# A change to a kernel

A Trainium2 kernel in raw Bass. Each change is traced through the code before it is run; then its result is given, and at the end why.

## The inputs

From the reference program:

~~~python
D_MODEL = 1024
BATCH = 1
SEQ = 512
DEPTH = 4
CHUNK = 64
N_MIXERS = 3
EPS = 1e-6
N_FOX = (DEPTH + 2) // 3
N_S5 = (DEPTH + 1) // 3
N_POOL = DEPTH // 3
FOX_HEADS = 16
FOX_HEAD_DIM = D_MODEL // FOX_HEADS
Q_BLOCK = 128
FOX_IN = 3 * D_MODEL + FOX_HEADS
FORGET_BIAS_CENTER = 3.0
S5_GROUP = 16
S5_GROUPS = D_MODEL // S5_GROUP
S5_STATE = 64
S5_DT_MIN = 1e-3
S5_DT_MAX = 1e-1
POOL_WINDOWS = (2, 4, 8, 16)
POOL_GROUPS = len(POOL_WINDOWS)
POOL_WIDTH = D_MODEL // POOL_GROUPS
D_FF = -(-8 * D_MODEL // (3 * 256)) * 256
F32 = jnp.float32
DEPTH_2 = 2
MLA_HEADS = 8
QK_NOPE_DIM = 64
QK_ROPE_DIM = 32
V_HEAD_DIM = 64
Q_LORA_RANK = 256
KV_LORA_RANK = 128
QK_HEAD_DIM = QK_NOPE_DIM + QK_ROPE_DIM
D_ATTN = MLA_HEADS * V_HEAD_DIM
ROPE_THETA = 10000.0
SSD_HEADS = 8
SSD_HEAD_DIM = 64
SSD_GROUPS = 2
SSD_STATE = 128
CONV_WIDTH = 4
CHUNK_2 = 128
D_SSD = SSD_HEADS * SSD_HEAD_DIM
D_CONV = D_SSD + 2 * SSD_GROUPS * SSD_STATE
D_MIX = D_ATTN + D_SSD
N_MOD = 6
def setup_inputs(seed=0):
    out = dict(first_inputs(seed))
    for name, value in second_inputs(seed + 1).items():
        if name != "x":
            out[name + "_2"] = value
    return out
def setup_inputs(seed=0):
    import zlib
    import numpy as np
    out = dict(_drawn_inputs(seed))
    spreads = {}
    factors = {'s5_a_re': 8.0,
     'pool_b': 8.0,
     'norm2_w_2': 2.722,
     'b_ada_2': 3.353,
     'q_a_norm_w_2': 8.0,
     'kv_a_norm_w_2': 8.0,
     'q_nope_norm_w_2': 8.0,
     'q_pe_norm_w_2': 8.0,
     'k_nope_norm_w_2': 8.0,
     'k_pe_norm_w_2': 8.0,
     'conv_b_2': 8.0,
     'd_skip_2': 3.04,
     'ssd_norm_w_2': 3.938}
    for name, (base, spread) in spreads.items():
        noise = np.random.default_rng([zlib.crc32(name.encode()), seed]).standard_normal(out[name].shape)
        drawn = base * np.exp(spread * noise) if base else spread * noise
        out[name] = __import__('jax').numpy.asarray(drawn.astype(out[name].dtype))
    for name, factor in factors.items():
        out[name] = (out[name] * factor).astype(out[name].dtype)
    return out
~~~

## The kernel

This version passes the check below. Parts that the changes do not touch are left out, as marked.

~~~python
from contextlib import ExitStack, contextmanager
import numpy as np
import concourse.bass as bass
from concourse import mybir
F32 = mybir.dt.float32
F32R = mybir.dt.float32r
BF16 = mybir.dt.bfloat16
I32 = mybir.dt.int32
ALU = mybir.AluOpType
ACT = mybir.ActivationFunctionType
AX = mybir.AxisListType
P = 128
S = 512
ST = S // P
D = 1024
DK = D // P
FF = 2816
FK = FF // P
EPS = 1e-6
FH = 16
G5, N5, C5 = 64, 64, 16
WINDOWS = (2, 4, 8, 16)
MH = 8
NOPE, ROPE = 64, 32
QH = NOPE + ROPE
# ... lines 26 to 30 left out
BIG = -1e30
SLOT = DK * 512
FH_K = FK // 2
# ... lines 34 to 39 left out
        self.sem = sem
        self.done = 0
    def at(self, n):
        return n + self.done
SEMAPHORES = """
    diag_ready rms_spread ada_in ada_summed ada_done
    w_hi_ready prod_done hi_ready
    h_ready turned sp_y sp_u sp_e sp_ln c_ready v_taken exp_ready pt_ready o_taken max_ready p_turned pv_done
    cm_ready q_staged k_staged ck_done logits_ready logits_taken quad_taken diff_ready pooled pads_clear
    biased s5_rows s5_step s5_loaded s5_act bin_ready cin_ready bt_ready bu_taken x_ready ct_ready5 y_taken
    b_turned c_turned bu_ready y_ready angles second_loaded sines conv_ready acs_ready
    cb_ready acsT_ready xdtd_ready bt_ready2 st_ready am_ready decay_ready xdt_ready l_ready sc_ready
# ... lines 52 to 58 stand in the diff
    return not isinstance(n, int) or n > 0
class Chain:
    def __init__(self, sem):
        self.sem, self.base, self.k = sem, 0, 0
    def __call__(self, eng, ins):
        self.k += 1
        ins.then_inc(self.sem, 1)
        eng.wait_ge(self.sem, self.base + self.k)
    @contextmanager
    def loop(self, eng, n, per):
# ... lines 69 to 75 left out
    at, n = {}, 0
    for name, rows in (("mix", 32), ("ffn", 32), ("final", 8), ("s5_d", 8), ("pool_b", 8), ("pool_s", 8)):
        at[name] = n
# ... lines 79 to 81 left out
        at[name] = n
        n += rows
    for name, rows in (("q_a", 4), ("kv_a", 2), ("conv_b", 16), ("ssd_n", 8), ("conv_w", 64), ("c", 8)):
        at[name] = n
# ... lines 86 to 88 left out
def shape_constants():
    ident = np.eye(P)
    rot = np.zeros((P, P))
    for i in range(ROPE // 2):
        rot[NOPE + ROPE // 2 + i, NOPE + i] = -1
        rot[NOPE + i, NOPE + ROPE // 2 + i] = 1
    last = np.zeros((P, P))
    last[P - 1] = 1
    future = np.where(np.arange(P)[None, :] > np.arange(P)[:, None], BIG, 0)
    half = (np.arange(P)[:, None] // N5 == (np.arange(P)[None, :] % 32) // C5).astype(float)
    rc = np.stack([1 / np.minimum(np.arange(16) + 1, w) for w in WINDOWS]).reshape(1, 64) * np.ones((P, 1))
    inv = (1.0 / (np.float32(10000.0) ** (np.arange(0, ROPE, 2, dtype=np.float32) / np.float32(ROPE)))).astype(np.float32)
    invc = np.zeros((P, 1))
    invc[NOPE:QH, 0] = np.tile(inv, 2)
# ... lines 103 to 109 stand in the diff
        n += v.shape[1]
    return at, np.concatenate(list(parts.values()), axis=1).astype(np.float32)
CONST_AT, CONSTS = shape_constants()
SPREAD = np.zeros((32, 2 * MH, QH), np.float32)
for _n in range(2 * MH):
    SPREAD[2 * _n, _n, :NOPE] = 1
    SPREAD[2 * _n + 1, _n, NOPE:] = 1
SPREAD = SPREAD.reshape(32, -1)
class Machine:
    def __init__(self, nc, ctx, d):
        self.nc, self.d, self.ctx = nc, d, ctx
        def sb(name, shape, dt=F32):
            return ctx.enter_context(nc.sbuf_tensor(name, shape, dt))
        base = nc.sbuf_base
        base = ((base() if callable(base) else base) + 31) // 32 * 32
        sb("arena", [P, (2 * DK + FK) * S + 4 * HALF_SLOT])
        def at(name, floats, shape, dt=F32):
            return nc.alloc_sbuf_tensor_at(name, shape, dt, offset=base + 4 * floats)
        self.h = at("hT", 0, [P, DK, S])
        self.act = at("act", DK * S, [P, FK, S])
        self.misc = at("misc", (DK + FK) * S, [P, 18 * S])
        self.h_hi = at("h_hi", 0, [P, DK, S], F32R)
        self.h_lo = at("h_lo", DK * S, [P, DK, S], F32R)
        self.a_hi = at("a_hi", 2 * DK * S, [P, FH_K, S], F32R)
        self.a_lo = at("a_lo", (2 * DK + FH_K) * S, [P, FH_K, S], F32R)
# ... lines 135 to 141 stand in the diff
        self.std = sb("std", [P, S])
        self.rstd = sb("rstd", [P, S])
        self.consts = sb("consts", [P, CONSTS.shape[1]])
        self.cols = sb("cols", [P, 384])
        self.mean_w = sb("mean_w", [P, P])
        self.ones = sb("ones", [P, P])
        self.identb = sb("identb", [P, P], BF16)
        self.futureb = sb("futureb", [P, P], BF16)
        self.pastb = sb("pastb", [P, P], BF16)
        self.eps = sb("eps", [P, 1])
# ... lines 152 to 161 left out
        self.gather = self.c("gather")
        self.spread = sb("spread", [32, 16 * QH])
        self.rowmask = sb("rowmask", [P, 4])
        self.ones16 = sb("ones16", [FH, S])
        self.small = sb("small", [P, 512])
        self.wf = sb("wf", [P, 2, DK, FH])
        self.mod = sb("mod", [P, 2, 48])
        self.tok_v = self.act[:, 0:8, :].rearrange("p a s -> p (a s)").rearrange("p (t d) -> p t d", t=ST)
        self.tok_out = self.act[:, 8:16, :].rearrange("p a s -> p (a s)").rearrange("p (t d) -> p t d", t=ST)
        self.ps = ctx.enter_context(nc.psum_tensor("ps", [P, 8, S], F32))
        self.w_in = [ctx.enter_context(nc.semaphore(f"w_in{i}")) for i in range(2)]
        self.chunk_done = ctx.enter_context(nc.semaphore("chunk_done"))
        self.counts = {name: Count(ctx.enter_context(nc.semaphore(name))) for name in SEMAPHORES}
        self.sem = {name: c.sem for name, c in self.counts.items()}
        self.dve = Chain(ctx.enter_context(nc.semaphore("dve_chain")))
        self.acts = Chain(ctx.enter_context(nc.semaphore("act_chain")))
        self.pool = Chain(ctx.enter_context(nc.semaphore("pool_chain")))
    def c(self, name):
        a, b = CONST_AT[name]
        return self.consts[:, a:b]
# ... lines 182 to 185 left out
    def at(self, name, n):
        return n + self.counts[name].done
    def loads(self, todo):
        def run(sp):
# ... lines 190 to 199 left out
    def load_one(self, sp, load, c0, j, slot, wait):
        aps = load(j, self.w[slot])
        if wait:
            sp.wait_ge(self.chunk_done, j + (c0 - 1))
        for dst, src in aps:
            sp.dma_start(dst, src).then_inc(self.w_in[slot], 32 // len(aps))
def finish(m, **totals):
    for name, n in totals.items():
        m.count(name).done += n
class Stage:
# ... lines 210 to 215 left out
    def vector(self, e): pass
    def scalar(self, e): pass
    def gpsimd(self, e): pass
    def end(self): pass
    def landed(self, pe, j, parity):
        if isinstance(j, int):
            pe.wait_ge(self.m.w_in[parity], 32 * ((self.c0 + j) // 2 + 1))
        else:
            i, u = j
            pe.wait_ge(self.m.w_in[parity], i * 32 + 32 * ((self.c0 + u) // 2 + 1))
# ... lines 226 to 241 left out
def val(j):
    return j if isinstance(j, int) else j[0] * 2 + j[1]
def par(j):
    return (j if isinstance(j, int) else j[1]) % 2
# ... lines 246 to 251 left out
            e.wait_ge(m.sem["sq_ready"], m.at("sq_ready", k + 1))
# ... lines 253 to 255 left out
            last.then_inc(m.sem["sq_used"], 1)
# ... lines 257 to 264 left out
                e.wait_ge(m.sem["sq_used"], m.at("sq_used", k - 1))
            nc.scalar.activation(m.sq[:, k % 2, :], m.x[:, k, :], ACT.Square).then_inc(m.sem["sq_ready"], 1)
        e.wait_ge(m.sem["sq_used"], m.at("sq_used", DK))
        nc.scalar.activation(m.rms[:], m.ps[:, 7, 0:ST], ACT.Sqrt, bias=m.eps[:, 0:1]).then_inc(m.sem["std_ready"], 1)
    def vector(self, e):
        m, nc = self.m, self.m.nc
        e.wait_ge(m.sem["std_ready"], m.at("std_ready", 1))
        m.dve(e, nc.vector.reciprocal(m.rms[:], m.rms[:]))
        for t in range(ST):
            nc.vector.tensor_scalar(m.diag[:, t, :], m.c("ident"), m.rms[:, t:t + 1], None, ALU.mult).then_inc(m.sem["diag_ready"], 1)
        e.wait_ge(m.sem["rms_spread"], m.at("rms_spread", 1))
    def end(self):
        finish(self.m, sq_ready=DK, sq_used=DK, std_ready=1, diag_ready=ST, rms_spread=1)
# ... lines 278 to 285 left out
                e.wait_ge(m.sem["h_scaled"], m.at("h_scaled", k + 1))
# ... lines 287 to 289 left out
    def vector(self, e):
        m, nc = self.m, self.m.nc
        self.stats.vector(e)
        out = m.sem["h_scaled" if self.shift else "h_ready"]
        for k in range(DK):
            nc.vector.scalar_tensor_tensor(self.dst(k), m.x[:, k, :], self.gain(k), m.ps[:, 6, :], ALU.mult, ALU.mult).then_inc(out, 1)
    def dst(self, k):
        return self.m.h[:, k, :]
    def end(self):
        self.stats.end()
        finish(self.m, h_ready=DK)
        if self.shift:
            finish(self.m, h_scaled=DK)
class GateUp(Stage):
# ... lines 304 to 308 left out
        self.src = w.rearrange("(k p) n -> p k n", p=P)
# ... lines 310 to 312 left out
    def tensor(self, e):
        m, nc = self.m, self.m.nc
        h_ready, taken = m.count("h_ready"), m.count("pair_taken")
# ... lines 316 to 330 left out
    def scalar(self, e):
        m, nc = self.m, self.m.nc
        taken, half = m.count("pair_taken"), m.count("half_ready")
# ... lines 334 to 342 left out
    def vector(self, e):
        m, nc = self.m, self.m.nc
        taken, half = m.count("pair_taken"), m.count("half_ready")
# ... lines 346 to 357 left out
    def end(self):
        if self.norm:
            self.norm.end()
        finish(self.m, pair_taken=self.n, half_ready=self.n)
class Project(Stage):
    def __init__(self, m, w, src, gate=None, turn=None, tok=None):
        super().__init__(m)
        self.tok = tok if tok is not None else m.tok_out
        self.srcs, self.gate, self.turn = src, gate, turn
# ... lines 367 to 372 left out
    def tensor(self, e):
        m, nc = self.m, self.m.nc
        taken = m.count("out_taken")
        if self.turn:
            for k in range(self.turn):
# ... lines 378 to 380 left out
                    last = nc.tensor.transpose(m.ps[:, 4 + k % 4, t * P:(t + 1) * P], self.tok[:, t, k * P:(k + 1) * P], m.c("ident"))
                last.then_inc(m.sem["turned"], 1)
        def chunk(j):
            slot = (self.c0 + par(j)) % 2
            self.landed(e, j, slot)
            if not (isinstance(j, int) and j < 2):
                e.wait_ge(taken.sem, val(j) + (taken.done - 1))
# ... lines 388 to 393 left out
            last.then_inc(m.chunk_done, 1)
        pairs(e, self.n, 2, chunk)
    def vector(self, e):
        m, nc = self.m, self.m.nc
        taken = m.count("out_taken")
        for k in range(self.turn or 0):
            e.wait_ge(m.sem["turned"], m.at("turned", k + 1))
            nc.vector.tensor_copy(m.h[:, k, :], m.ps[:, 4 + k % 4, :]).then_inc(m.sem["h_ready"], 1)
        def chunk(j):
            e.wait_ge(m.chunk_done, val(j) + (self.c0 + 1))
# ... lines 404 to 407 left out
            last.then_inc(taken.sem, 1)
        for j in range(self.n):
            chunk(j)
    def end(self):
        finish(self.m, out_taken=self.n, h_ready=self.turn or 0, turned=self.turn or 0)
class Softplus:
    def __init__(self, m, y, a, b, out):
        self.m, self.y, self.a, self.b, self.out = m, y, a, b, out
    def scalar(self, e):
# ... lines 417 to 419 left out
        nc.scalar.activation(self.a, self.a, ACT.Exp, scale=-1.0).then_inc(m.sem["sp_e"], 1)
# ... lines 421 to 434 left out
    def end(self):
        finish(self.m, sp_y=1, sp_e=1, sp_u=1, sp_ln=1)
class FoxV(Stage):
# ... lines 438 to 446 left out
    def tensor(self, e):
        m, nc = self.m, self.m.nc
        self.norm.tensor(e)
        for j in range(2):
            slot = (self.c0 + j) % 2
# ... lines 452 to 454 left out
                e.wait_ge(m.sem["sp_y"], m.at("sp_y", 1))
            for k in range(DK):
                if j == 0:
                    e.wait_ge(m.sem["h_ready"], m.at("h_ready", k + 1))
                for t in range(ST):
                    last = nc.tensor.matmul(m.ps[:, 4 * j + t, :], m.h[:, k, t * P:(t + 1) * P], v[:, k, :], start=k == 0, stop=k == DK - 1)
# ... lines 461 to 471 stand in the diff
        for j in range(2):
            e.wait_ge(m.chunk_done, self.c0 + j + 1)
# ... lines 474 to 479 stand in the diff
        e.wait_ge(m.chunk_done, self.c0 + 1)
        nc.vector.tensor_scalar(self.sp.y, m.ps[0:FH, 4, :], m.small[0:FH, self.l:self.l + 1], -1.0, ALU.add, ALU.mult).then_inc(m.sem["sp_y"], 1)
# ... lines 482 to 493 stand in the diff
        if j >= lag:
            return p, j - lag
        return (p - 1 if isinstance(p, int) else (p[0], p[1] - 1)), j - lag + self.per
    def s(self, p, j):
        return val(p) * self.per + j
    def setup_views(self):
        m = self.m
        v = m.misc
        self.lg = [v[:, i * S:(i + 1) * S] for i in (8, 9)]
        self.pb = [v[:, i * S:(i + 1) * S] for i in (10, 11)]
        self.pt = [v[:, i * S:(i + 1) * S] for i in (12, 13)]
        self.nm = m.small[:, 100:104]
        self.rs = m.small[:, 104:108]
        self.ri = m.small[:, 108:110]
    def logits(self, e, p, j):
        m, nc, s, t = self.m, self.m.nc, self.s(p, j), j % ST
        if due(s - 1):
            e.wait_ge(m.sem[self.taken], m.at(self.taken, s - 1))
        q, k = self.q(p, j), self.k(p, j)
        nc.tensor.matmul(m.ps[:, 4 + j % 2, 0:(t + 1) * P], q[:, t * P:(t + 1) * P], k[:, 0:(t + 1) * P], start=True, stop=False)
        nc.tensor.matmul(m.ps[:, 4 + j % 2, t * P:(t + 1) * P], m.identb[:], m.futureb[:], start=False, stop=True).then_inc(m.sem["logits_ready"], 1)
    def turn(self, e, p, j):
        m, nc, s, t = self.m, self.m.nc, self.s(p, j), j % ST
        e.wait_ge(m.sem["exp_ready"], m.at("exp_ready", s + 1))
        if due(s):
            e.wait_ge(m.sem["pt_ready"], m.at("pt_ready", s))
        for b in range(t + 1):
            last = nc.tensor.transpose(m.ps[:, 6, b * P:(b + 1) * P], self.pb[j % 2][:, b * P:(b + 1) * P], m.c("ident"))
        last.then_inc(m.sem["p_turned"], 1)
    def times_v(self, e, p, j):
        m, nc, s, t = self.m, self.m.nc, self.s(p, j), j % ST
        e.wait_ge(m.sem["pt_ready"], m.at("pt_ready", s + 1))
        if due(s):
            e.wait_ge(m.sem["o_taken"], m.at("o_taken", s))
# ... lines 528 to 530 left out
        last.then_inc(m.sem["pv_done"], 1)
    def exp(self, e, p, j):
        m, nc, s, t = self.m, self.m.nc, self.s(p, j), j % ST
        n = (t + 1) * P
        e.wait_ge(m.sem["max_ready"], m.at("max_ready", s + 1))
        if due(s - 1):
            e.wait_ge(m.sem["p_turned"], m.at("p_turned", s - 1))
        last = nc.scalar.activation(self.pb[j % 2][:, 0:n], self.logit_src(j)[:, 0:n], ACT.Exp, bias=self.nm[:, j % 4:j % 4 + 1],
                                    scale=self.scale, accum_out=self.rs[:, j % 4:j % 4 + 1])
        last.then_inc(m.sem["exp_ready"], 1)
    def copy_turned(self, e, p, j):
        m, nc, s, t = self.m, self.m.nc, self.s(p, j), j % ST
        e.wait_ge(m.sem["p_turned"], m.at("p_turned", s + 1))
        if due(s - 1):
            e.wait_ge(m.sem["pv_done"], m.at("pv_done", s - 1))
        nc.scalar.activation(self.pt[j % 2][:, 0:(t + 1) * P], m.ps[:, 6, 0:(t + 1) * P], ACT.Copy).then_inc(m.sem["pt_ready"], 1)
    def output(self, e, p, j):
        m, nc, s, t = self.m, self.m.nc, self.s(p, j), j % ST
        e.wait_ge(m.sem["pv_done"], m.at("pv_done", s + 1))
        m.dve(e, nc.vector.reciprocal(self.ri[:, j % 2:j % 2 + 1], self.rs[:, j % 4:j % 4 + 1]))
        nc.vector.tensor_scalar(self.out(p, j), m.ps[:, 7, (j % 2) * 64:(j % 2) * 64 + 64], self.ri[:, j % 2:j % 2 + 1], None, ALU.mult).then_inc(m.sem["o_taken"], 1)
    def run(self, e, chain, per, now, later, prologue):
# ... lines 553 to 569 left out
                    unit((i, 1 + u))
        for p in range(1 + 2 * n2, self.units):
            unit(p)
        for j in range(max(lag for lag, _ in later)):
            for lag, piece in later:
                if j < lag:
                    piece(e, *self.prev(self.units, j, lag))
# ... lines 577 to 698 stand in the diff
        self.norm, self.dst = norm, dst
        self.n = w.shape[1] // 512
        self.wv = w.rearrange("(k p) n -> p k n", p=P)
    def load(self, j, slot):
        return [(slot[:, 0:DK * 512].rearrange("p (k n) -> p k n", k=DK), self.wv[:, :, bass.ds(j * 512, 512)])]
    def tensor(self, e):
        m, nc = self.m, self.m.nc
        self.norm.tensor(e)
        for j in range(self.n):
            slot = (self.c0 + j) % 2
# ... lines 709 to 717 left out
            last.then_inc(m.chunk_done, 1)
# ... lines 719 to 721 left out
    def copies(self, e):
        m, nc = self.m, self.m.nc
        for j in range(self.n):
            e.wait_ge(m.chunk_done, self.c0 + j + 1)
            nc.scalar.activation(self.dst(j), m.ps[:, 4 * (j % 2):4 * (j % 2) + 4, :], ACT.Copy).then_inc(m.sem["quad_taken"], 1)
    def vector(self, e):
        self.norm.vector(e)
    def end(self):
        self.norm.end()
        finish(self.m, quad_taken=self.n)
class PoolMix(Stage):
# ... lines 733 to 738 left out
    def gpsimd(self, e):
        m = self.m
        m.nc.gpsimd.memset(m.misc[:, 0:4 * 544], 0.0).then_inc(m.sem["pads_clear"], 1)
    def tensor(self, e):
# ... lines 743 to 754 left out
        last.then_inc(m.chunk_done, 1)
    def scalar(self, e):
        m, nc = self.m, self.m.nc
        self.norm.scalar(e)
        for o in range(DK):
            if o < DK - 1:
                e.wait_ge(m.sem["pooled"], m.at("pooled", o + 1))
            else:
                e.wait_ge(m.chunk_done, self.c0 + 1)
            nc.scalar.activation(m.act[:, 8 + o, :], m.ps[:, o, :], ACT.Identity, bias=m.col("pool_b", o)).then_inc(m.sem["biased"], 1)
    def vector(self, e):
# ... lines 766 to 768 left out
        e.wait_ge(m.sem["pads_clear"], m.at("pads_clear", 1))
        bufs = [m.misc[:, i * 1088:(i + 1) * 1088].rearrange("p (a n) -> p a n", a=2) for i in range(2)]
        for g, w in enumerate(WINDOWS):
# ... lines 772 to 781 left out
            m.dve(e, nc.vector.tensor_tensor(dst[:, :, 0:16], a[:, :, 16:32], m.c("rc")[:, 16 * g:16 * g + 16].rearrange("p (a n) -> p a n", a=1).broadcast_to([P, 2, 16]), ALU.mult))
            nc.vector.scalar_tensor_tensor(dst[:, :, 16:512], a[:, :, 32:528], 1.0 / w, hg[:, :, 16:512], ALU.mult, ALU.subtract)
            nc.vector.tensor_tensor(dst[:, :, 0:16], dst[:, :, 0:16], hg[:, :, 0:16], ALU.subtract).then_inc(m.sem["diff_ready"], 1)
# ... lines 785 to 789 left out
    def end(self):
        self.norm.end()
        finish(self.m, pads_clear=1, diff_ready=4, pooled=DK - 1, biased=DK)
# ... lines 793 to 800 left out
    def vector(self, e): pass
    def end(self):
        finish(self.m, h_ready=DK)
def s5_buffers(m):
    v = {}
    at = 0
# ... lines 807 to 813 left out
class S5Prepare(Stage):
# ... lines 815 to 826 left out
    def tensor(self, e):
# ... lines 828 to 830 left out
        src = (b["a0"][0:32, 0:128], b["a0"][0:32, 128:256], b["a1"][0:32, 0:128])
        for i in range(3):
            last = nc.tensor.transpose(m.ps[:, 5, 32 * i:32 * i + 32], src[i], m.c("ident")[0:32, 0:32])
        last.then_inc(m.sem["turned"], 1)
# ... lines 835 to 858 left out
        e.wait_ge(m.sem["turned"], m.at("turned", 1))
# ... lines 860 to 866 left out
        for part in TURN_PARTS:
# ... lines 868 to 913 left out
    def end(self):
        finish(self.m, s5_loaded=16 * 7, s5_rows=1, turned=1, s5_step=2, s5_act=2)
# ... lines 916 to 928 left out
    def vector(self, e):
        self.prepare.rows(e)
        self.norm.vector(e)
        self.prepare.vector(e)
    def end(self):
        super().end()
        self.prepare.end()
class S5Scan(Stage):
# ... lines 937 to 945 left out
                last = nc.tensor.transpose(m.ps[:, 6, i * P:(i + 1) * P], self.tin()[i], m.c("ident"))
# ... lines 947 to 950 left out
                last = nc.tensor.transpose(m.ps[:, 7, i * P:(i + 1) * P], self.tin()[2 + i], m.c("ident"))
# ... lines 952 to 1022 left out
    def vector(self, e):
# ... lines 1024 to 1027 left out
        half = m.c("half").rearrange("p (r g c) -> p r g c", r=4, g=2)
# ... lines 1029 to 1031 left out
        def prep_b(q):
            for i, k in enumerate(("bbr", "bbi")):
                src = b[k].rearrange("p (i g c) -> p i g c", i=32, g=1)[:, bass.ds(q * 4, 4), :, :].broadcast_to([P, 4, 2, C5])
# ... lines 1035 to 1037 left out
            for i, k in enumerate(("btr", "bti")):
                src = m.ps[:, 6, i * P:(i + 1) * P].rearrange("p (a n) -> p a n", a=1).broadcast_to([P, 4, P])
                last = tt(b[k].rearrange("p (r n) -> p r n", r=4), rowm, src, ALU.mult)
            last.then_inc(m.sem["bt_ready"], 1)
        def prep_c(q):
            for i, k in enumerate(("cr", "ci")):
                src = b[k].rearrange("p (q a n) -> p q a n", q=8, a=1)[:, bass.ds(q, 1), :, :].rearrange("p q a n -> p (q a) n").broadcast_to([P, 2, N5])
# ... lines 1045 to 1048 left out
            stt(ct[1], m.ps[:, 7, P:2 * P], -1.0, m.c("half"), ALU.mult, ALU.mult).then_inc(m.sem["ct_ready5"], 1)
# ... lines 1050 to 1091 left out
    def end(self):
        n = 4 * DK
        finish(self.m, bin_ready=DK, cin_ready=DK, b_turned=DK, c_turned=DK, bt_ready=DK, ct_ready5=DK, bu_ready=n, bu_taken=n,
               x_ready=n, y_ready=n, y_taken=DK)
# ... lines 1096 to 1125 left out
    def vector(self, e):
        m, nc = self.m, self.m.nc
        e.wait_ge(m.sem["ada_done"], m.at("ada_done", self.n))
        flat = m.mod[:, :, :].rearrange("p l n -> p (l n)")[:, self.first:self.first + self.n]
        b = COL["b_ada"] + self.first
        m.dve(e, nc.vector.tensor_tensor(flat, m.ps[:, 4, 0:self.n], m.cols[:, b:b + self.n], ALU.add))
    def end(self):
        finish(self.m, ada_in=16 * self.n, ada_summed=self.n, ada_done=self.n)
class SecondSetup(Stage):
    def sync(self, e):
        m, d = self.m, self.m.d
        ld = m.count("second_loaded")
        with m.nc.allow_non_contiguous_dma(reason="short parameter vectors"):
# ... lines 1139 to 1146 left out
            for h in range(2):
                src = d["d_skip_2"].rearrange("l (t h) -> h (l t)", h=2)[h:h + 1, :].broadcast_to([64, 8])
# ... lines 1149 to 1166 left out
        for part in TURN_PARTS:
# ... lines 1168 to 1180 left out
    def end(self):
        finish(self.m, second_loaded=16 * 17, angles=1, sines=2)
# ... lines 1183 to 1191 left out
        self.tiles = [[(0, P), (P, P), (2 * P, P), (D_ZI - QH, QH)]] + [[(b * P, P) for b in range(4)]] * 3
# ... lines 1193 to 1196 left out
    def gpsimd(self, e):
        m = self.m
        m.nc.gpsimd.memset(self.pad[:, :, 0:3], 0.0).then_inc(m.sem["pads_clear"], 1)
# ... lines 1200 to 1229 left out
        e.wait_ge(m.sem["pads_clear"], m.at("pads_clear", 1))
# ... lines 1231 to 1255 left out
    def end(self):
        self.norm.end()
        self.sp.end()
        finish(self.m, quad_taken=4, conv_ready=8, pads_clear=1)
# ... lines 1260 to 1282 left out
        ident = m.c("ident")
        tr, mm = nc.tensor.transpose, nc.tensor.matmul
        ps = m.ps
# ... lines 1286 to 1300 left out
        for i, src in enumerate((self.dt, self.acs)):
# ... lines 1302 to 1306 left out
        mm(ps[:, 1, 0:32], m.c("last"), self.acsT, start=True, stop=True).then_inc(m.sem["last_spread"], 1)
# ... lines 1308 to 1416 left out
            ts(self.am[h % 2], self.acs, m.c("ident")[0:MH, h:h + 1], None, ALU.mult).then_inc(m.sem["am_ready"], 1)
# ... lines 1418 to 1456 left out
    def end(self):
        finish(self.m, cb_done=2, bt_done=2, xt_done=ST, acs_ready=1, cb_ready=2, rows_turned=1, acsT_ready=1, last_spread=1,
               xdtd_ready=ST - 1, bt_ready2=2, st_ready=ST - 1, st_done=ST - 1, am_ready=MH, decay_ready=1, xdt_ready=ST, l_ready=MH,
               bc_ready=MH, bm_ready=MH, sc_ready=MH, cth_ready=MH, y_gated=4, yh_done=MH, ysq_ready=4, ysq_used=4,
               a_ready=1, cd_ready=1, dec_arg=1, e_ready=MH, ystd_ready=2)
class LatentUp(Stage):
# ... lines 1463 to 1470 left out
        self.tok_v = mi[:, 4 * S:8 * S].rearrange("p (t n) -> p t n", t=ST)
        self.rs = [m.std, m.rstd]
        self.tmp = [mi[0:QH, 8 * S:9 * S], mi[0:QH, 9 * S:10 * S]]
        self.stat = mi[0:32, 10 * S:11 * S]
# ... lines 1475 to 1481 left out
        mm, ps = nc.tensor.matmul, m.ps
# ... lines 1483 to 1485 left out
        slot = self.c0 % 2
# ... lines 1487 to 1521 left out
            mm(ps[0:QH, 2 + n % 2, :], m.spread[:, n * QH:(n + 1) * QH], self.stat, start=True, stop=True).then_inc(m.sem["stat_spread"], 1)
# ... lines 1523 to 1564 left out
    def gpsimd(self, e):
        m, nc = self.m, self.m.nc
        for h in range(MH):
            nc.gpsimd.tensor_copy(self.item(MH + h)[NOPE:QH], self.kpe).then_inc(m.sem["kpe_copied"], 1)
        for n in range(self.ITEMS):
            e.wait_ge(m.sem["rot_done"], m.at("rot_done", n + 1))
            nc.gpsimd.tensor_tensor(self.item(n), self.item(n), m.rope[0:QH, 0, :], ALU.mult).then_inc(m.sem["cos_done"], 1)
# ... lines 1572 to 1595 left out
    def end(self):
        n = self.ITEMS
        finish(self.m, lsq_ready=3, lsq_used=3, raw_taken=n, raw_ready=n, lat_ready=3, lv_taken=ST, lv_done=ST - 1, stat_ready=1, normed=n,
               stat_spread=n, isq_ready=n, isq_used=n, rot_taken=n, rot_done=n, lstd_ready=2, kpe_copied=MH, stat_std=1, cos_done=n)
class LatentAttention(Attention):
    units = MH
    per = ST
    scale = 1.0
# ... lines 1604 to 1610 left out
    def q(self, p, j):
        return self.qs[par(p)]
    def k(self, p, j):
        return self.m.act[0:QH, bass.ds(val(p) + 12, 1), :].rearrange("p a s -> p (a s)")
    def v(self, p, j, b):
        return self.up.tok_v[:, b, bass.ds(val(p) * 64, 64)]
    def out(self, p, j):
        return self.tok[:, j, bass.ds(val(p) * 64, 64)]
    def tensor(self, e):
        m = self.m
        def now(p, j):
            if j == 0:
                e.wait_ge(m.sem["q_staged"], m.at("q_staged", val(p) + 1))
            self.logits(e, p, j)
        self.run(e, None, 0, now, [(1, self.turn), (2, self.times_v)], lambda: None)
    def logit_src(self, j):
        return self.m.ps[:, 4 + j % 2, :]
    def stage(self, e, p):
        m, nc = self.m, self.m.nc
        src = m.act[0:QH, bass.ds(val(p) + 4, 1), :].rearrange("p a s -> p (a s)")
        nc.scalar.activation(self.qs[par(p)], src, ACT.Copy, scale=QH ** -0.5).then_inc(m.sem["q_staged"], 1)
    def scalar(self, e):
        def now(p, j):
            self.exp(e, p, j)
            if j == 2 and not (isinstance(p, int) and p == self.units - 1):
                self.stage(e, p + 1 if isinstance(p, int) else (p[0], p[1] + 1))
        self.run(e, None, 0, now, [(1, self.copy_turned)], lambda: self.stage(e, 0))
    def vector(self, e):
        m, nc = self.m, self.m.nc
        def now(p, j):
            s, n = self.s(p, j), (j + 1) * P
            e.wait_ge(m.sem["logits_ready"], m.at("logits_ready", s + 1))
            nc.vector.tensor_reduce(self.nm[:, j % 4:j % 4 + 1], m.ps[:, 4 + j % 2, 0:n], AX.X, ALU.max, negate=True).then_inc(m.sem["max_ready"], 1)
        self.run(e, m.dve, self.per, now, [(2, self.output)], lambda: None)
    def end(self):
        self.finish_steps()
        finish(self.m, q_staged=self.units)
# ... lines 1648 to 1675 left out
    def end(self):
        self.stats.end()
        finish(self.m, h_ready=DK, h_scaled=DK, hi_ready=DK)
class Split(Stage):
# ... lines 1680 to 1693 left out
    def ahead(self, e, j, engine):
# ... lines 1695 to 1703 left out
        nxt = (j + 1 if isinstance(j, int) else (j[0], j[1] + 1)) if own else 0
# ... lines 1705 to 1723 left out
    def end(self):
        finish(self.m, prod_done=self.n, w_hi_ready=self.n - self.off() + (1 if self.after else 0))
# ... lines 1726 to 1759 left out
    def gpsimd(self, e):
        if self.ada:
            self.ada.gpsimd(e)
# ... lines 1763 to 1792 left out
    def end(self):
        super().end()
        if self.ada:
            self.ada.end()
        if self.norm:
            self.norm.end()
        finish(self.m, pair_taken=self.n, half_ready=self.n)
# ... lines 1800 to 1829 left out
    def end(self):
        super().end()
        finish(self.m, out_taken=self.n)
class Setup(Stage):
# ... lines 1834 to 1867 left out
    def gpsimd(self, e):
        m, nc = self.m, self.m.nc
        r = m.count("filled")
        nc.gpsimd.memset(m.act[:, 8, 0:384], 0.0).then_inc(r.sem, 1)
        for n, (buf, value) in enumerate(((m.mean_w, 1.0 / D), (m.ones, 1.0), (m.eps, EPS), (m.ones16, 1.0))):
            e.wait_ge(r.sem, n + 1)
            nc.gpsimd.memset(buf[:], value).then_inc(r.sem, 1)
    def tensor(self, e):
        m, nc = self.m, self.m.nc
        moved, taken = m.count("turned"), m.count("turn_taken")
# ... lines 1878 to 1894 left out
    def vector(self, e):
        m, nc = self.m, self.m.nc
        moved, taken = m.count("turned"), m.count("turn_taken")
# ... lines 1898 to 1902 left out
        for k in range(DK):
            e.wait_ge(moved.sem, moved.at(k + 1))
            nc.vector.tensor_copy(m.x[:, k, :], m.ps[:, k % 4, :]).then_inc(taken.sem, 1)
        e.wait_ge(moved.sem, moved.at(DK + 1))
        nc.vector.tensor_copy(m.cols[:], m.ps[:, 4, 0:384]).then_inc(taken.sem, 1)
    def end(self):
        finish(self.m, turned=DK + 1, turn_taken=DK + 1, x_loaded=16, params_loaded=16 * 21, filled=5)
class Store(Stage):
    def tensor(self, e):
        m, nc = self.m, self.m.nc
        moved, taken = m.count("turned"), m.count("turn_taken")
        for t in range(ST):
            for f in range(2):
                n = 2 * t + f
                if n >= 4:
                    e.wait_ge(taken.sem, taken.at(n - 3))
# ... lines 1919 to 1921 left out
    def vector(self, e):
        m, nc = self.m, self.m.nc
        moved, taken = m.count("turned"), m.count("turn_taken")
        for n in range(8):
            e.wait_ge(moved.sem, moved.at(n + 1))
            nc.vector.tensor_copy(m.act[:, n, :], m.ps[:, n % 4, :]).then_inc(taken.sem, 1)
    def sync(self, e):
        m = self.m
        taken, stored = m.count("turn_taken"), m.count("stored")
        out = m.d["out"].rearrange("a (t p) (f n) -> (a t) f p n", p=P, f=2)
        for n in range(8):
            e.wait_ge(taken.sem, taken.at(n + 1))
# ... lines 1934 to 1942 left out
    def vector(self, e): self.norm.vector(e)
    def end(self): self.norm.end()
# ... lines 1945 to 1983 left out
def swiglu(m, out, gate_up, down, norm, gate=None, units=None):
    parts = []
    for half in range(2):
        ada = AdaUnits(m, units + half * (FH_K + 1), FH_K + 1) if units is not None else None
        parts += [SplitGateUp(m, gate_up, half, None if half else norm, ada), SplitDown(m, down, half, gate)]
    for a, b in zip(parts, parts[1:]):
        a.after, b.before = b, a
    out += parts
def plan(m, d):
    out = []
    for l in range(4):
        mix = Norm(m, lambda k, l=l: m.col("mix", 8 * l + k))
# ... lines 1996 to 2002 stand in the diff
            out.append(S5Scan(m))
            out.append(GateUp(m, d["s5_w_glu"][0], D, Gelu(m), glu=True))
        else:
            out.append(PoolMix(m, mix))
        swiglu(m, out, d["ffn_w_gate_up"][l], d["ffn_w_down"][l], SplitNorm(m, lambda k, l=l: m.col("ffn", 8 * l + k)),
               units=l * 2 * (FH_K + 1))
    out.append(FinalNorm(m, Norm(m, lambda k: m.col("final", k))))
# ... lines 2010 to 2030 left out
def kernel(**inputs):
# ... lines 2032 to 2041 left out
    d["spread"] = nc.dram_tensor("in_spread", SPREAD.shape, F32, kind="ExternalInput").ap()
# ... lines 2043 to 2047 left out
~~~

## The check

Each version is built for the chip and then run in the instruction-level simulator with its race detector on. The run must end, and the outputs must be finite and agree with the reference within bounds. A version can fail by a data race, a semaphore race, a deadlock, NaN or inf, wrong values, a read of memory that it has not written, or a refusal by the build. The simulator fills memory that was never written with NaN and refuses most reads of bytes that still belong to an earlier tile.

## Change 1, to the kernel above

~~~diff
--- before.py
+++ after.py
@@ -52,7 +52,7 @@
     cth_ready y_gated ysq_ready cb_done bt_done last_spread dec_arg bc_ready bm_ready ysq_used e_ready yh_done
     a_ready rows_turned cd_ready xt_done st_done ystd_ready lsq_ready raw_taken lat_ready lv_taken stat_ready
     normed isq_ready rot_taken lsq_used raw_ready isq_used kpe_copied lv_done rot_done lstd_ready stat_std
-    cos_done stat_spread ct_ready filled sq_ready sq_used std_ready h_scaled pair_taken half_ready out_taken
+    cos_done stat_spread c_high p_scaled o_done sum_ready filled sq_ready sq_used std_ready h_scaled pair_taken half_ready out_taken
     x_loaded params_loaded turn_taken stored
 """.split()
 def due(n):
@@ -103,7 +103,9 @@
     gather = np.zeros((P, 62))
     gather[:NOPE, 30] = 1 / NOPE
     gather[NOPE:QH, 31] = 1 / ROPE
-    parts = dict(gather=gather, ident=ident, rot=rot, last=last, future=future, past=future.T, half=half, rc=rc, inv=invc)
+    sel = np.zeros((P, FH))
+    sel[:FH] = sel[32:32 + FH] = -np.eye(FH)
+    parts = dict(sel=sel, gather=gather, ident=ident, rot=rot, last=last, future=future, past=future.T, half=half, rc=rc, inv=invc)
     at, n = {}, 0
     for k, v in parts.items():
         at[k] = (n, n + v.shape[1])
@@ -135,7 +137,9 @@
         w0 = (2 * DK + FK) * S
         self.w_hi = [at(f"w_hi{i}", w0 + i * HALF_SLOT, [P, HALF_SLOT], F32R) for i in range(2)]
         self.w_lo = [at(f"w_lo{i}", w0 + (2 + i) * HALF_SLOT, [P, HALF_SLOT], F32R) for i in range(2)]
+        self.chl = at("chl", (DK + FK + 17) * S, [P, S], F32R)
         self.x = sb("xT", [P, DK, S])
+        self.sel = sb("sel", [P, FH], F32R)
         self.w = [sb(f"w{i}", [P, SLOT]) for i in range(2)]
         self.sg = sb("sg", [P, 2, 2, S])
         self.sq = sb("sq", [P, 2, S])
@@ -461,11 +465,6 @@
                 if j == 0:
                     f = nc.tensor.matmul(m.ps[0:FH, 4, :], m.wf[:, self.l, k, :], m.h[:, k, :], start=k == 0, stop=k == DK - 1)
             (f if j == 0 else last).then_inc(m.chunk_done, 1)
-        e.wait_ge(m.sem["c_ready"], m.at("c_ready", 1))
-        e.wait_ge(m.sem["v_taken"], m.at("v_taken", 1))
-        for t in range(ST):
-            last = nc.tensor.transpose(m.ps[:, 0, t * FH:(t + 1) * FH], m.misc[0:FH, 16 * S + t * P:16 * S + (t + 1) * P], m.c("ident")[0:FH, 0:FH])
-        last.then_inc(m.sem["turned"], 1)
     def scalar(self, e):
         m, nc = self.m, self.m.nc
         self.norm.scalar(e)
@@ -474,6 +473,13 @@
             nc.scalar.activation(m.tok_v[:, :, j * 512:(j + 1) * 512], m.ps[:, 4 * j:4 * j + 4, :], ACT.Copy).then_inc(m.sem["v_taken"], 1)
             if j == 0:
                 self.sp.scalar(e)
+        e.wait_ge(m.sem["c_ready"], m.at("c_ready", 1))
+        e.wait_ge(m.sem["pads_clear"], m.at("pads_clear", 1))
+        m.acts(e, nc.scalar.activation(m.sel[:], m.c("sel"), ACT.Copy))
+        nc.scalar.activation(m.chl[0:FH, :], m.misc[0:FH, 16 * S:17 * S], ACT.Copy).then_inc(m.sem["c_high"], 1)
+    def gpsimd(self, e):
+        m = self.m
+        m.nc.gpsimd.memset(m.chl[:].bitcast(F32), 0.0).then_inc(m.sem["pads_clear"], 1)
     def vector(self, e):
         m, nc = self.m, self.m.nc
         self.norm.vector(e)
@@ -482,12 +488,12 @@
         e.wait_ge(m.sem["sp_y"], m.at("sp_y", 1))
         self.sp.vector(e)
         nc.vector.tensor_tensor_scan(m.misc[0:FH, 16 * S:17 * S], m.ones16[0:FH, :], self.sp.out, 0.0, ALU.mult, ALU.subtract).then_inc(m.sem["c_ready"], 1)
-        e.wait_ge(m.sem["turned"], m.at("turned", 1))
-        nc.vector.tensor_copy(m.small[:, 16:16 + ST * FH], m.ps[:, 0, 0:ST * FH]).then_inc(m.sem["ct_ready"], 1)
+        e.wait_ge(m.sem["c_high"], m.at("c_high", 1))
+        m.dve(e, nc.vector.tensor_tensor(m.chl[32:32 + FH, :], m.misc[0:FH, 16 * S:17 * S], m.chl[0:FH, :].bitcast(F32), ALU.subtract))
     def end(self):
         self.norm.end()
         self.sp.end()
-        finish(self.m, v_taken=2, c_ready=1, turned=1, ct_ready=1)
+        finish(self.m, v_taken=2, c_ready=1, c_high=1, pads_clear=1)
 class Attention(Stage):
     taken = "exp_ready"
     def prev(self, p, j, lag):
@@ -577,122 +583,168 @@
     def finish_steps(self):
         n = self.units * self.per
         finish(self.m, logits_taken=n, logits_ready=n, exp_ready=n, pt_ready=n, p_turned=n, o_taken=n, pv_done=n, max_ready=n)
-class FoxAttention(Attention):
-    n = units = FH // 2
-    per = 2 * ST
-    scale = 1.0
-    taken = "logits_taken"
+class FoxAttention(Stage):
+    n = FH // 2
     def __init__(self, m, l):
         super().__init__(m)
-        self.l = l
         self.wv = m.d["fox_w_in"][l].rearrange("(k p) n -> p k n", p=P)
-        self.setup_views()
         v = m.misc
         self.qs = [v[:, i * S:(i + 1) * S] for i in (0, 1)]
         self.ks = [v[:, i * S:(i + 1) * S] for i in (2, 3)]
-        self.ck = [[v[:, (4 + 2 * i + h) * S:(5 + 2 * i + h) * S] for h in range(2)] for i in range(2)]
-        self.cm = [v[0:FH, i * S:(i + 1) * S] for i in (14, 15)]
-        self.c16 = v[0:FH, 16 * S:17 * S]
+        start = [0, 128, 384, 768]
+        self.pb = [[v[:, (4 + 3 * i) * S + start[t]:(4 + 3 * i) * S + start[t] + (t + 1) * P] for t in range(ST)] for i in range(2)]
+        self.pt = [v[:, (10 + 3 * i) * S:(10 + 3 * i) * S + 1280] for i in range(2)]
+        self.nm, self.rs, self.ri = m.small[:, 100:108], m.small[:, 108:116], m.small[:, 116:124]
+    PT_AT = [0, 512, 1024, 896]
     def load(self, j, slot):
         v = slot[:, 0:DK * 256].rearrange("p (k g n) -> p k g n", k=DK, g=2)
         return [(v[:, :, g, :], self.wv[:, :, bass.ds(j * P + g * D, P)]) for g in range(2)]
-    def q(self, p, j):
-        h = j // ST * 64
-        return self.qs[par(p)][h:h + 64, :]
-    def k(self, p, j):
-        h = j // ST * 64
-        return self.ks[par(p)][h:h + 64, :]
-    def v(self, p, j, b):
-        return self.m.tok_v[:, b, bass.ds(val(p) * P + (j // ST) * 64, 64)]
-    def out(self, p, j):
-        return self.m.tok_out[:, j % ST, bass.ds(val(p) * P + (j // ST) * 64, 64)]
-    def logit_src(self, j):
-        return self.lg[j % 2]
-    def nxt(self, p):
-        return p + 1 if isinstance(p, int) else (p[0], p[1] + 1)
+    def stat(self, buf, s, t):
+        i = 4 * (s % 2) + t
+        return buf[:, i:i + 1]
     def project(self, e, p, ks):
         m, nc = self.m, self.m.nc
-        slot = (self.c0 + par(p)) % 2
+        if p >= self.n:
+            return
+        slot = (self.c0 + p) % 2
         v = m.w[slot][:, 0:DK * 256].rearrange("p (k g n) -> p k g n", k=DK, g=2)
         for k in ks:
             if k == 0:
                 self.landed(e, p, slot)
+                if p:
+                    e.wait_ge(m.sem["q_staged"], m.at("q_staged", p))
+                    e.wait_ge(m.sem["k_staged"], m.at("k_staged", p))
             for g in range(2):
                 last = nc.tensor.matmul(m.ps[:, g, :], v[:, k, g, :], m.h[:, k, :], start=k == 0, stop=k == DK - 1)
             if k == DK - 1:
                 last.then_inc(m.chunk_done, 1)
-    def spread(self, e, p):
-        m, nc = self.m, self.m.nc
-        e.wait_ge(m.sem["cm_ready"], m.at("cm_ready", val(p) + 1))
-        for h in range(2):
-            last = nc.tensor.matmul(m.ps[:, 2 + h, :], m.ones[0:FH, :], self.cm[h], start=True, stop=True)
-        last.then_inc(m.sem["ck_done"], 1)
+    def logits(self, e, s, t):
+        m, nc, i = self.m, self.m.nc, ST * s + t
+        p, h, n = s // 2, 64 * (s % 2), (t + 1) * P
+        if t == 0 and s % 2 == 0:
+            e.wait_ge(m.sem["q_staged"], m.at("q_staged", p + 1))
+            e.wait_ge(m.sem["k_staged"], m.at("k_staged", p + 1))
+        if i >= 2:
+            e.wait_ge(m.sem["exp_ready"], m.at("exp_ready", i - 1))
+        out = m.ps[:, 2 + t % 2, 0:n]
+        nc.tensor.matmul(out, m.sel[:, s:s + 1].broadcast_to([P, P]), m.chl[:, 0:n], start=True, stop=False)
+        nc.tensor.matmul(out, self.qs[p % 2][h:h + 64, t * P:n], self.ks[p % 2][h:h + 64, 0:n], start=False, stop=False)
+        nc.tensor.matmul(m.ps[:, 2 + t % 2, t * P:n], m.identb[:], m.futureb[:], start=False, stop=True).then_inc(m.sem["logits_ready"], 1)
+    def turn(self, e, s, t):
+        m, nc, i = self.m, self.m.nc, ST * s + t
+        e.wait_ge(m.sem["p_scaled"], m.at("p_scaled", i + 1))
+        if t == 0 and s:
+            e.wait_ge(m.sem["pt_ready"], m.at("pt_ready", 3 * s))
+        for b in range(t + 1):
+            at = self.PT_AT[b] + (t - b) * P
+            last = nc.tensor.transpose(m.ps[:, 4 + at // S, at % S:at % S + P], self.pb[s % 2][t][:, b * P:(b + 1) * P], m.c("ident"))
+        if t == ST - 1:
+            last.then_inc(m.sem["p_turned"], 1)
+    def times_v(self, e, s):
+        m, nc = self.m, self.m.nc
+        e.wait_ge(m.sem["pt_ready"], m.at("pt_ready", 3 * (s + 1)))
+        if s % 2 == 0 and s:
+            e.wait_ge(m.sem["o_taken"], m.at("o_taken", s // 2))
+        h = 64 * (s % 2)
+        for b in range(ST):
+            n = (ST - b) * P
+            last = nc.tensor.matmul(m.ps[h:h + 64, 7, b * P:S], m.tok_v[:, b, s * 64:s * 64 + 64], self.pt[s % 2][:, self.PT_AT[b]:self.PT_AT[b] + n], start=b == 0, stop=b == ST - 1)
+        last.then_inc(m.sem["pv_done"], 1)
     def tensor(self, e):
         m = self.m
-        split = {0: (0, 1), 1: (2, 3), 2: (4,), 3: (5,), 4: (6,), 5: (7,)}
-        def prologue():
-            self.project(e, 0, range(DK))
-            self.spread(e, 0)
-        def now(p, j):
-            if j == 0:
-                e.wait_ge(m.sem["q_staged"], m.at("q_staged", val(p) + 1))
-                e.wait_ge(m.sem["k_staged"], m.at("k_staged", val(p) + 1))
-            self.logits(e, p, j)
-            if not (isinstance(p, int) and p == self.units - 1):
-                self.project(e, self.nxt(p), split.get(j, ()))
-                if j == 6:
-                    self.spread(e, self.nxt(p))
-        self.run(e, None, 0, now, [(1, self.turn), (2, self.times_v)], prologue)
-    def stage_act(self, e, p):
-        m, nc = self.m, self.m.nc
-        e.wait_ge(m.chunk_done, val(p) + (self.c0 + 1))
-        nc.scalar.activation(self.qs[par(p)], m.ps[:, 0, :], ACT.Copy, scale=64 ** -0.5)
-        e.wait_ge(m.sem["ck_done"], m.at("ck_done", val(p) + 1))
-        for h in range(2):
-            last = nc.scalar.activation(self.ck[par(p)][h], m.ps[:, 2 + h, :], ACT.Copy)
-        last.then_inc(m.sem["q_staged"], 1)
+        self.project(e, 0, range(DK))
+        for s in range(FH):
+            pieces = ((0,), (1,), (2,), (3,)) if s % 2 == 0 else ((4, 5), (6, 7), (), ())
+            for t in range(ST):
+                self.logits(e, s, t)
+                if t == 0 and s >= 2:
+                    self.times_v(e, s - 2)
+                self.project(e, s // 2 + 1, pieces[t])
+                if s:
+                    self.turn(e, s - 1, t)
+        self.times_v(e, FH - 2)
+        for t in range(ST):
+            self.turn(e, FH - 1, t)
+        self.times_v(e, FH - 1)
+    def stage_q(self, e, p):
+        m, nc = self.m, self.m.nc
+        e.wait_ge(m.chunk_done, self.c0 + p + 1)
+        if p >= 2:
+            e.wait_ge(m.sem["logits_ready"], m.at("logits_ready", 2 * ST * (p - 1)))
+        nc.scalar.activation(self.qs[p % 2], m.ps[:, 0, :], ACT.Copy, scale=64 ** -0.5).then_inc(m.sem["q_staged"], 1)
+    def stage_k(self, e, p):
+        m, nc = self.m, self.m.nc
+        e.wait_ge(m.chunk_done, self.c0 + p + 1)
+        if p >= 2:
+            e.wait_ge(m.sem["logits_ready"], m.at("logits_ready", 2 * ST * (p - 1)))
+        nc.vector.tensor_copy(self.ks[p % 2], m.ps[:, 1, :]).then_inc(m.sem["k_staged"], 1)
+    def turned(self, e, s, copy, part):
+        m = self.m
+        e.wait_ge(m.sem["p_turned"], m.at("p_turned", s + 1))
+        if s >= 2:
+            e.wait_ge(m.sem["pv_done"], m.at("pv_done", s - 1))
+        n = 256 if part == 2 else S
+        copy(self.pt[s % 2][:, part * S:part * S + n], m.ps[:, 4 + part, 0:n]).then_inc(m.sem["pt_ready"], 1)
     def scalar(self, e):
-        def now(p, j):
-            self.exp(e, p, j)
-            if j == 6 and not (isinstance(p, int) and p == self.units - 1):
-                self.stage_act(e, self.nxt(p))
-        self.run(e, None, 0, now, [(1, self.copy_turned)], lambda: self.stage_act(e, 0))
-    def masked_c(self, e, p):
-        m, nc = self.m, self.m.nc
-        if due(val(p)):
-            e.wait_ge(m.sem["ck_done"], m.at("ck_done", val(p)))
-        for h in range(2):
-            last = nc.vector.tensor_scalar(self.cm[h], self.c16, m.c("ident")[0:FH, bass.ds(val(p) * 2 + h, 1)], None, ALU.mult)
-        last.then_inc(m.sem["cm_ready"], 1)
-    def stage_dve(self, e, p):
-        m, nc = self.m, self.m.nc
-        e.wait_ge(m.chunk_done, val(p) + (self.c0 + 1))
-        nc.vector.tensor_copy(self.ks[par(p)], m.ps[:, 1, :]).then_inc(m.sem["k_staged"], 1)
-    def vector(self, e):
-        m, nc = self.m, self.m.nc
-        def prologue():
-            self.masked_c(e, 0)
-            self.stage_dve(e, 0)
-        def now(p, j):
-            s, t, n = self.s(p, j), j % ST, (j % ST + 1) * P
-            if j == 0:
-                e.wait_ge(m.sem["q_staged"], m.at("q_staged", val(p) + 1))
-            e.wait_ge(m.sem["logits_ready"], m.at("logits_ready", s + 1))
-            if due(s - 1):
-                e.wait_ge(m.sem["exp_ready"], m.at("exp_ready", s - 1))
-            cq = m.small[:, bass.ds(val(p) * 2 + (16 + t * FH + j // ST), 1)]
-            nc.vector.scalar_tensor_tensor(self.lg[j % 2][:, 0:n], m.ps[:, 4 + j % 2, 0:n], cq, self.ck[par(p)][j // ST][:, 0:n], ALU.add, ALU.subtract).then_inc(m.sem["logits_taken"], 1)
-            e.wait_ge(m.sem["logits_taken"], m.at("logits_taken", s + 1))
-            nc.vector.tensor_reduce(self.nm[:, j % 4:j % 4 + 1], self.lg[j % 2][:, 0:n], AX.X, ALU.max, negate=True).then_inc(m.sem["max_ready"], 1)
-            if not (isinstance(p, int) and p == self.units - 1):
-                if j == 4:
-                    self.masked_c(e, self.nxt(p))
-                if j == 6:
-                    self.stage_dve(e, self.nxt(p))
-        self.run(e, m.dve, self.per, now, [(2, self.output)], prologue)
-    def end(self):
-        self.finish_steps()
-        finish(self.m, q_staged=self.n, k_staged=self.n, cm_ready=self.n, ck_done=self.n)
+        m, nc = self.m, self.m.nc
+        copy = lambda out, src: nc.scalar.activation(out, src, ACT.Copy)
+        self.stage_q(e, 0)
+        for s in range(FH):
+            for t in range(ST):
+                i = ST * s + t
+                e.wait_ge(m.sem["max_ready"], m.at("max_ready", i + 1))
+                if s >= 2:
+                    e.wait_ge(m.sem["p_turned"], m.at("p_turned", s - 1))
+                nc.scalar.activation(self.pb[s % 2][t], m.ps[:, 2 + t % 2, 0:(t + 1) * P], ACT.Exp, bias=self.stat(self.nm, s, t),
+                                     accum_out=self.stat(self.rs, s, t)).then_inc(m.sem["exp_ready"], 1)
+                if s % 2 and t == 1 and s // 2 + 1 < self.n:
+                    self.stage_q(e, s // 2 + 1)
+            if s:
+                self.turned(e, s - 1, copy, 1)
+        self.turned(e, FH - 1, copy, 1)
+    def gpsimd(self, e):
+        m, nc = self.m, self.m.nc
+        for i in range(ST * FH):
+            s, t = divmod(i, ST)
+            e.wait_ge(m.sem["sum_ready"], m.at("sum_ready", i + 1))
+            nc.gpsimd.tensor_scalar(self.pb[s % 2][t], self.pb[s % 2][t], self.stat(self.ri, s, t), None, ALU.mult).then_inc(m.sem["p_scaled"], 1)
+    def vector(self, e):
+        m, nc = self.m, self.m.nc
+        copy = nc.vector.tensor_copy
+        def reciprocal(i):
+            s, t = divmod(i, ST)
+            e.wait_ge(m.sem["exp_ready"], m.at("exp_ready", i + 1))
+            if s >= 2:
+                e.wait_ge(m.sem["p_scaled"], m.at("p_scaled", i - 7))
+            nc.vector.reciprocal(self.stat(self.ri, s, t), self.stat(self.rs, s, t)).then_inc(m.sem["sum_ready"], 1)
+        def output(p):
+            e.wait_ge(m.sem["pv_done"], m.at("pv_done", 2 * p + 2))
+            copy(m.act[:, 8 + p, :], m.ps[:, 7, :]).then_inc(m.sem["o_taken"], 1)
+        self.stage_k(e, 0)
+        for s in range(FH):
+            for t in range(ST):
+                i = ST * s + t
+                e.wait_ge(m.sem["logits_ready"], m.at("logits_ready", i + 1))
+                if s >= 2:
+                    e.wait_ge(m.sem["exp_ready"], m.at("exp_ready", i - 7))
+                nc.vector.tensor_reduce(self.stat(self.nm, s, t), m.ps[:, 2 + t % 2, 0:(t + 1) * P], AX.X, ALU.max, negate=True).then_inc(m.sem["max_ready"], 1)
+                if i:
+                    reciprocal(i - 1)
+                if s % 2 and t == 1 and s // 2 + 1 < self.n:
+                    self.stage_k(e, s // 2 + 1)
+            if s >= 2 and s % 2:
+                output(s // 2 - 1)
+            if s:
+                self.turned(e, s - 1, copy, 0)
+                self.turned(e, s - 1, copy, 2)
+        reciprocal(ST * FH - 1)
+        self.turned(e, FH - 1, copy, 0)
+        self.turned(e, FH - 1, copy, 2)
+        output(self.n - 1)
+    def end(self):
+        n = ST * FH
+        finish(self.m, logits_ready=n, exp_ready=n, max_ready=n, sum_ready=n, p_scaled=n, p_turned=FH, pt_ready=3 * FH, pv_done=FH, o_taken=self.n,
+               q_staged=self.n, k_staged=self.n)
 class Linear(Stage):
     def __init__(self, m, w, norm, dst):
         super().__init__(m)
@@ -1996,7 +2048,7 @@
         if l % 3 == 0:
             out.append(FoxV(m, l // 3, mix))
             out.append(FoxAttention(m, l // 3))
-            out.append(Project(m, d["fox_w_out"][l // 3], lambda k: m.h[:, k, :], turn=DK))
+            out.append(Project(m, d["fox_w_out"][l // 3], lambda k: m.act[:, 8 + k, :]))
         elif l == 1:
             four = lambda j: m.act[:, 4 * j:4 * j + 4, :]
             out.append(S5In(m, d["s5_w_in"][0], mix, four))
~~~

### Trace

1. Hunks in order.
- Semaphores: `ct_ready` goes; `c_high`, `p_scaled`, `o_done`, `sum_ready` come.
- Constant `sel` [128,16]: −1 on the diagonals at rows 0–15 and 32–47.
- `chl` [128,512] F32R over `misc` 17S–18S; SBUF `sel` F32R.
- FoxV PE loses the `c_ready` and `v_taken` waits and the bank 0 transposes.
- FoxV ACT fills `sel` and `chl[0:16]`; GpSimd zeroes `chl` (`pads_clear`).
- FoxV DVE writes `chl[32:48]`; totals change.
- FoxAttention is rewritten: banks 0–1 projection, 2–3 logits, 4–6 transposes, 7 output; `small` 100:124.
- Project reads `act[:, 8+k]`, no `turn`.

2. Who writes `chl` and `sel` before PE reads 128 partitions? The memset covers all of `chl`. ACT waits `c_ready` 1 and `pads_clear` 1, copies all of `sel` through `m.acts`, writes rows 0–15 and raises `c_high`. DVE waits `c_high`, writes rows 32–47 inside `m.dve`, then raises `k_staged`. `logits(0,0)` waits `q_staged` 1 and `k_staged` 1, so every byte is written and ordered. The Softplus buffer offsets are left out.

3. Removed waits. `project(0)` writes banks 0–1, which FoxV's `v_taken` copy reads, and no printed wait now joins them. The memset also has no wait against earlier users of those arena bytes. The code that joins stages is left out. The printed old code wrote bank 0 in `project` with no wait on `ct_ready`, and the norm reads `m.x` with only `sq_used` waits printed. Both point to a join in those lines, so no race follows from the printed text.

4. Values. The first matmul gives out[q,k] = −(chl[s,k] + chl[32+s,k]) = −c_k. The old logit was qk + c_q − c_k; c_q is constant along a row and cancels in max, exp and sum. `qs` keeps the scale 64^−0.5, and heads take rows h = 0 or 64 of pair s//2. GpSimd multiplies `pb` by `ri` before the transpose, so normalisation is kept.

5. Layout. `pb[0]` spans 4S to 4S+1280, `pb[1]` starts at 7S, `pt` at 10S and 13S, ending 15.5S. Nothing overlaps `qs`/`ks` (0–4S), c (16S) or `chl`. With `PT_AT`, key block 0 takes 0–512 (bank 4), block 1 512–896 and block 3 896–1024 (bank 5), block 2 1024–1280 (bank 6, 256 columns). The copies of 512, 512 and 256 columns match. `times_v` block b reads (4−b)·128 columns into `ps[h:h+64, 7, b*P:S]`, with queries t = b..3 in order. Bank 7 then holds 128 features by 512 tokens, feature-major, and lands in `act[:, 8+p]`, apart from `tok_v` in `act` 0–7.

6. Accumulation bits. The Trainium skill, PSUM — Partial Sum Buffer, states that a starting matmul clears bits only on its bank and the quadrants it writes. The odd head's `start` on partitions 64–127 leaves 0–63 alone, and b = 0 writes all 512 columns before the narrower adds. In the logits, the starting matmul covers 0:n and both later ones add inside it. That page warns of different row tiles writing one bank: (0,2) on row 0 and (1,0) on row 64 share bank 2, and `exp_ready` ≥ 3 at i = 4 separates them.

7. Bank reuse.
- Logit i waits `exp_ready` i−1, so exp i−2 on that bank is done; that exp waited for its max. DVE and ACT read the bank in turn via `max_ready`.
- `turn(s,0)` waits `pt_ready` 3s. ACT reads bank 5, DVE banks 4 and 6.
- `times_v(2)` waits `o_taken` 1, `times_v(14)` waits 7; `output(p)` waits `pv_done` 2p+2.
- `project(p)` at k = 0 waits `q_staged` and `k_staged` p.
Each bank has one engine at a time.

8. Can mixed increments meet `pt_ready`? Two engines add three per head. Increments of head s+1 need `p_turned` s+2, and `turn(s+1,0)` itself waits 3(s+1). The count cannot pass a multiple of three early, and only multiples are awaited.

9. SBUF reuse, period eight steps. `nm` at i waits `exp_ready` i−7; `ri` waits `p_scaled` i−7. Exp (s,t) rewrites `pb` and `rs` after `p_turned` s−1: `turn(s−2,3)` waited `p_scaled`, which waited `sum_ready`, so the reciprocal, scale and transposes of head s−2 are complete. `pt[s%2]` waits `pv_done` s−1. `stage_q(2)` and `stage_k(2)` wait `logits_ready` 8, the end of pair 0. Neighbouring GpSimd scales touch different `pb` pieces, each behind its own wait.

10. Deadlock by hand.
- s = 0: the projection of pair 1 takes k = 0..3; logit 2 needs exp 0, which needs max 0, which is free.
- s = 1: `turn(0,3)` needs `p_scaled` 4, from `reciprocal(3)`, issued after max 4, which needs logit (1,0), already issued. k = 6,7 follow logit (1,1), so `chunk_done` arrives for `stage_q(1)` after exp (1,1).
- s = 2: `times_v(0)` needs `pt_ready` 3, given after loop 1 on ACT and DVE, both needing only `p_turned` 1.
- s = 3: `output(0)` needs `pv_done` 2, from `times_v(1)` at t = 0. s = 4: `times_v(2)` finds `o_taken` 1.
- End: `times_v(14)` needs `pt_ready` 45 and `output(6)`, both in loop 15. `reciprocal(63)` follows, then `turn(15,3)`, `pt_ready` 48, `pv_done` 16 and `output(7)`.
No cycle appears.

11. Totals. `logits_ready`, `max_ready`, `exp_ready`, `sum_ready` and `p_scaled` reach 64; `p_turned` and `pv_done` 16; `pt_ready` 48; `o_taken` 7+1 = 8; staging 1+7 = 8; `chunk_done` 8. FoxV adds one each to `c_high` and `pads_clear`. All agree with `finish`. Three more semaphores bring the kernel's count to about 120.

12. Operand legality. GpSimd touches SBUF only. The `tensor_tensor` has both inputs at partition 0, which is what the Trainium skill, VectorE: DVE Perf Modes, says the back end compares; its output starts at quadrant 1. PSUM writes are fp32 and at most 512 columns. The output tile at partition 64 is a listed column position. Two operands are new in kind: a zero-step stationary `m.sel[:, s:s + 1].broadcast_to([P, P])` in F32R, and F32R rows zeroed through `bitcast(F32)`. The Trainium skill does not say whether the build accepts either, so they remain open risks and not findings. Space grows by 128 bytes per partition.

13. Weighing. No race, ambiguous wait, cycle, unwritten read or wrong index follows from the printed lines. The open points, in the order they would be met, are a build refusal of the F32R operands (step 12), then the stage join (step 3) and the unseen uses of `misc` 17S and `small` 110:124. The riskiest new access is PE's read of `chl` and `sel`, closed by `e.wait_ge(m.sem["k_staged"], m.at("k_staged", p + 1))` and its `q_staged` twin. The version is expected to pass.

Verdict before the run: it passes the check (chance of passing: 60 in 100).

### Result

The version passed the check. It also gave the right result on a Trainium2 chip.

## Why change 1 passed

A near version failed with a data race:

~~~text
PsumBankConflict: PSUM bank conflict (core 0): PE WRITE(ps) and the earlier PE WRITE(ps) both use PSUM bank 2, partitions 0-31, and nothing orders them: the earlier instruction is PE instruction #180 and engine PE is only synchronized with PE instructions through #172. PSUM collision: two Tensor Engine matmuls from different row tiles (stationary operands at SBUF partitions 0 and 64, tiling mode 64x128) write the same PSUM bank quadrant (partitions 0-127 and 0-127) without ordering. The PE array runs different row tiles of one tiling mode concurrently; on trn2 this is NRT error 1004 (PSUM_COLLISION) at 4 or more fp32 columns per matmul and silently wrong sums at 1-2 columns.
[cut]
~~~

From that version to this one:

~~~diff
--- before.py
+++ after.py
@@ -138,7 +138,7 @@
         self.w_hi = [at(f"w_hi{i}", w0 + i * HALF_SLOT, [P, HALF_SLOT], F32R) for i in range(2)]
         self.w_lo = [at(f"w_lo{i}", w0 + (2 + i) * HALF_SLOT, [P, HALF_SLOT], F32R) for i in range(2)]
-        self.chl = at("chl", (DK + FK + 17) * S, [64, S], F32R)
+        self.chl = at("chl", (DK + FK + 17) * S, [P, S], F32R)
         self.x = sb("xT", [P, DK, S])
-        self.sel = sb("sel", [64, FH], F32R)
+        self.sel = sb("sel", [P, FH], F32R)
         self.w = [sb(f"w{i}", [P, SLOT]) for i in range(2)]
         self.sg = sb("sg", [P, 2, 2, S])
@@ -476,5 +476,5 @@
         e.wait_ge(m.sem["c_ready"], m.at("c_ready", 1))
         e.wait_ge(m.sem["pads_clear"], m.at("pads_clear", 1))
-        m.acts(e, nc.scalar.activation(m.sel[:], m.c("sel")[0:64, :], ACT.Copy))
+        m.acts(e, nc.scalar.activation(m.sel[:], m.c("sel"), ACT.Copy))
         nc.scalar.activation(m.chl[0:FH, :], m.misc[0:FH, 16 * S:17 * S], ACT.Copy).then_inc(m.sem["c_high"], 1)
     def gpsimd(self, e):
@@ -628,5 +628,5 @@
             e.wait_ge(m.sem["exp_ready"], m.at("exp_ready", i - 1))
         out = m.ps[:, 2 + t % 2, 0:n]
-        nc.tensor.matmul(out, m.sel[:, s:s + 1].broadcast_to([64, P]), m.chl[:, 0:n], start=True, stop=False)
+        nc.tensor.matmul(out, m.sel[:, s:s + 1].broadcast_to([P, P]), m.chl[:, 0:n], start=True, stop=False)
         nc.tensor.matmul(out, self.qs[p % 2][h:h + 64, t * P:n], self.ks[p % 2][h:h + 64, 0:n], start=False, stop=False)
         nc.tensor.matmul(m.ps[:, 2 + t % 2, t * P:n], m.identb[:], m.futureb[:], start=False, stop=True).then_inc(m.sem["logits_ready"], 1)
~~~

The tightest place is `logits`, where three matmuls write `m.ps[:, 2 + t % 2, ...]` back to back with no wait between them. The Trainium skill, PSUM — Partial Sum Buffer, states that different row tiles of one tiling mode must not write one bank and quadrant unordered; the message gives the same rule.

In the near version `m.sel[:, s:s + 1].broadcast_to([64, P])` and a `[64, S]` `chl` made the starting matmul a 64-row tile at partition 0. For odd `s`, `h` is 64, so the next matmul, on `self.qs[p % 2][h:h + 64, t * P:n]`, is a 64-row tile at partition 64. At s = 1, t = 0 both write bank 2. The message gives partitions 0 and 64 and mode 64x128, and its numbers fit this pair. The wait `exp_ready` ≥ 3 orders PE through the last matmul of logit (0,2). Seven matmuls follow (two for k = 2, three for logit (0,3), two for k = 3), so the starting matmul of (1,0) is the eighth, as #180 is after #172.

With `broadcast_to([P, P])` and `[P, S]`, the starting matmul uses all 128 rows, so each group holds one 64-row matmul. Rows 64–127 add nothing: the constant `sel` is zero there, all of it is copied, and the memset covers `m.chl[:]`. Across groups, `exp_ready` ≥ i − 1 orders a bank's previous use. No chip run of the near version is shown; the skill page reports error 1004 for such writes.

The trace in hindsight. The forecast was right. Step 6 decided it, but only half: it applied the row-tile rule across groups, (0,2) against (1,0) with `exp_ready` ≥ 3, and never tested the matmuls inside one group, where the 128-row shape of `sel` and `chl` keeps the kernel right. Step 2 showed those 128 rows written.

The figure of step 12, "Space grows by 128 bytes per partition", holds: `sel` adds 16·4 = 64 bytes and `consts` another 64.

Step 3 rested on the left-out stage join; step 2 on left-out Softplus offsets. The pass settles both for the checker, and the build accepted the F32R operands of step 12.

To carry over. When a matmul is added to an accumulation group in one PSUM bank, check the row count and start partition of each stationary operand in that group, for every value of the head offset. Two 64-row operands at partitions 0 and 64 of one tiling mode, writing one bank and quadrant, need a wait or an explicit drain between them, or a change that takes the pair out of that rule, such as one of them widened to 128 rows over zeroed data.
